# A change to a kernel

A Trainium2 kernel in raw Bass. Each change is traced through the code before it is run; then its result is given, and at the end why.

## The inputs

From the reference program:

~~~python
D_MODEL = 1024
BATCH = 1
SEQ = 512
DEPTH = 2
GRID_W = 64
CTX_LEN = 256
N_EVEN = (DEPTH + 1) // 2
N_ODD = DEPTH // 2
EPS = 1e-6
ROPE_BASE = 10000.0
RET_HEADS = 4
RET_DK = 128
RET_DV = 128
RET_CHUNK = 128
RET_QK = RET_HEADS * RET_DK
RET_VW = RET_HEADS * RET_DV
LRU_WIDTH = 512
LRU_BLOCKS = 8
LRU_BLOCK = LRU_WIDTH // LRU_BLOCKS
LRU_CONV = 4
LRU_C = 8.0
AB_SPLITS = (RET_QK, 2 * RET_QK, 2 * RET_QK + RET_VW, 2 * RET_QK + 2 * RET_VW,
             2 * RET_QK + 2 * RET_VW + LRU_WIDTH)
AB_IN = 2 * RET_QK + 2 * RET_VW + 2 * LRU_WIDTH
AB_MIX = RET_VW + LRU_WIDTH
MLA_HEADS = 16
MLA_NOPE = 64
MLA_ROPE = 32
MLA_V = 64
MLA_Q_RANK = 384
MLA_KV_RANK = 256
MLA_IN = MLA_Q_RANK + MLA_KV_RANK + MLA_ROPE
MLA_Q_BLOCK = 128
MLA_SCALE = (MLA_NOPE + MLA_ROPE) ** -0.5
MOE_GROUPS = 4
MOE_PER_GROUP = 8
MOE_EXPERTS = MOE_GROUPS * MOE_PER_GROUP
MOE_TOPK = 2
MOE_HIDDEN = 512
MOE_BLOCK = 128
kernel_name = 'hybrid_retention_rglru_mla_hmoe_dit'
~~~

The reference program's inputs, by name, type and shape:

~~~text
x: float32 [1, 512, 1024]
c: float32 [1, 1024]
ctx: float32 [1, 256, 1024]
c_ctx: float32 [1024]
ada_w: float32 [2, 1024, 6144]
ada_b: float32 [2, 6144]
norm_g: float32 [2, 2, 1024]
ab_w_in: float32 [1, 1024, 3072]
ab_w_out: float32 [1, 1024, 1024]
ret_decay_logit: float32 [1, 2, 4]
lru_conv_w: float32 [1, 4, 512]
lru_conv_b: float32 [1, 512]
lru_gate_w: float32 [1, 2, 2, 8, 64, 64]
lru_gate_b: float32 [1, 2, 2, 512]
lru_lambda: float32 [1, 2, 512]
mla_w_in: float32 [1, 1024, 672]
mla_q_norm_g: float32 [1, 384]
mla_kv_norm_g: float32 [1, 256]
mla_w_uq: float32 [1, 384, 1536]
mla_w_ukv: float32 [1, 256, 2048]
mla_w_out: float32 [1, 1024, 1024]
moe_group_w: float32 [2, 1024, 4]
moe_group_b: float32 [2, 4]
moe_expert_w: float32 [2, 1024, 32]
moe_expert_b: float32 [2, 32]
moe_w_gate: float32 [2, 32, 1024, 512]
moe_w_up: float32 [2, 32, 1024, 512]
moe_w_down: float32 [2, 32, 512, 1024]
final_norm_g: float32 [1024]
~~~

## The kernel

This version passes the check below. Parts that the changes do not touch are left out, as marked.

~~~python
import math
from contextlib import ExitStack
import numpy as np
import concourse.bass as bass
from concourse import mybir
F32 = mybir.dt.float32
I32 = mybir.dt.int32
ALU = mybir.AluOpType
ACT = mybir.ActivationFunctionType
AX = mybir.AxisListType.X
P = 128
DM = 1024
SEQ = 512
CTX = 256
TOK = CTX + SEQ
DEPTH = 2
KD = DM // P
CT = CTX // P
NT = TOK // P
EPS = 1e-6
ROPE_BASE = 10000.0
GRID_W = 64
RH, RD = 4, 128
LW = 512
LT = LW // P
LB = 64
# ... lines 27 to 32 left out
G, EPG = 4, 8
E = G * EPG
HID = 512
HT_N = HID // P
CAP = P
ROUTES = G + E
BLOCKS = E + 2 * NT - 1
NONE = 4096
class Chain:
    def __init__(self, eng, sem, base=0):
        self.eng, self.sem, self.n = eng, sem, base
    def __call__(self, ins):
        self.n += 1
        ins.then_inc(self.sem, 1)
        self.eng.wait_ge(self.sem, self.n)
class Scope:
    def __init__(self, nc, tag):
        self.nc, self.tag, self.stack, self.sems = nc, tag, ExitStack(), []
# ... lines 51 to 58 left out
    def sb(self, name, shape, dt=F32, side=None):
        return self.stack.enter_context(self.nc.sbuf_tensor(f"{self.tag}_{name}", shape, dt, side=side))
    def ps(self, name, shape, dt=F32):
        return self.stack.enter_context(self.nc.psum_tensor(f"{self.tag}_{name}", shape, dt))
    def sem(self, name):
        self.sems.append(self.nc.alloc_semaphore(f"{self.tag}_{name}"))
        return self.sems[-1]
# ... lines 66 to 68 left out
    V = nc.vector
# ... lines 70 to 75 left out
def constants(nc, c):
    with Scope(nc, "const") as s:
        zeroed, made = s.sem("zeroed"), s.sem("made")
        block = s.block()
        @block.gpsimd
        def _(pool):
            nc.gpsimd.memset(c.ident[:], 0.0).then_inc(zeroed, 1)
            nc.gpsimd.memset(c.ones[:], 1.0).then_inc(zeroed, 1)
            pool.wait_ge(zeroed, 2)
            nc.gpsimd.affine_select(out=c.ident[:], in_=c.ident[:], compare_op=ALU.not_equal, fill=1.0,
                                    base=0, pattern=[[-1, P]], channel_multiplier=1).then_inc(made, 1)
            nc.gpsimd.affine_select(out=c.before[:], in_=c.ones[:], compare_op=ALU.is_gt, fill=0.0,
                                    base=0, pattern=[[1, P]], channel_multiplier=-1).then_inc(made, 1)
            pool.wait_ge(made, 2)
def carve(space):
    used = [0]
    def piece(_name, shape):
        size = math.prod(shape[1:])
        part = space[:, used[0]:used[0] + size]
# ... lines 95 to 99 left out
        return part
    return piece
class RowNorm:
    def __init__(self, nc, c, a, s, t0, x_ready, sb):
        self.nc, self.c, self.a, self.t0, self.x_ready, self.T = nc, c, a, t0, x_ready, NT - t0
        T = self.T
        self.g = sb("ng", [P, DM])
        self.junk = sb("njunk", [P, DM])
        self.ms, self.root, self.rstd, self.tmp = (s.sb(n, [P, T]) for n in ("nms", "nroot", "nrstd", "ntmp"))
        self.eps = s.sb("neps", [P, 1])
        self.g_ready, self.eps_set, self.sq_done, self.root_done = (
            s.sem(n) for n in ("norm_g_ready", "norm_eps_set", "norm_sq_done", "norm_root_done"))
    def square(self, act, t):
        nc, col = self.nc, slice(t, t + 1)
        if t == 0:
            act.wait_ge(self.eps_set, 1)
        self.x_ready(act, t)
        nc.scalar.activation(self.junk[:], self.c.X[:, self.t0 + t, :], ACT.Square,
                             accum_out=self.ms[:, col]).then_inc(self.sq_done, 1)
        act.wait_ge(self.sq_done, t + 1)
        nc.scalar.activation(self.root[:, col], self.ms[:, col], ACT.Sqrt, scale=1.0 / DM,
                             bias=self.eps[:]).then_inc(self.root_done, 1)
    def inverse(self, dve, link, t):
# ... lines 123 to 214 stand in the diff
        act.wait_ge(self.tr_done, 2 * t + 1)
        self.nc.scalar.copy(self.hT[:, 0:4, self.columns(t)], self.tp[0][:]).then_inc(self.ev_act, 1)
    def second_half(self, dve, t):
        if t >= self.ring:
# ... lines 219 to 224 stand in the diff
    link(V.tensor_tensor(tmp, rstd, rstd, ALU.mult))
    link(V.tensor_tensor(tmp, tmp, ms, ALU.mult))
    link(V.tensor_scalar(tmp, tmp, -0.5, 1.5, ALU.mult, ALU.add))
    link(V.tensor_tensor(rstd, rstd, tmp, ALU.mult))
PADL, PADR = CONV // 2, (CONV - 1) // 2
U_CTX = PADL
U_LAT = PADL + CTX + PADR + PADL
U_LEN = U_LAT + SEQ + PADR
def load_rows(eng, c, a, ready):
    for t in range(NT):
        rows = a["ctx"][0, t * P:(t + 1) * P, :] if t < CT else a["x"][0, (t - CT) * P:(t - CT + 1) * P, :]
        eng.dma_start(c.X[:, t, :], rows).then_inc(ready[t], 16)
def ab_project(nc, c, a, k, hT, rows, u, yT, space, gw, rest):
    with Scope(nc, "abp") as s:
        S = 2
# ... lines 240 to 243 left out
        NC = NW + LT
        NB = NC + 4 * LT
# ... lines 246 to 254 left out
        R, I = ([RI[:, (2 * n + i) * TOK:(2 * n + i + 1) * TOK] for i in range(2)] for n in range(2))
# ... lines 256 to 260 left out
        part = carve(rest)
# ... lines 262 to 267 left out
        PER = ROUNDS // DEPTH
# ... lines 269 to 277 left out
        bias0, bias = gt[:, 0:512], part("bias", [P, 512])
        craw = s.sb("craw", [P, 2, KD])
        sT = s.sb("sT", [P, KD, 32])
        scale, shift = s.sb("scale", [P, 2, KD]), s.sb("shift", [P, 2, KD])
        eps = s.sb("eps", [P, 1])
        ms, root, rstd, tmp = (s.sb(n, [P, NT]) for n in ("ms", "root", "rstd", "tmp"))
        ps = [s.ps(f"ps{i}", [P, 512]) for i in range(RB)]
# ... lines 285 to 307 left out
        block = s.block()
# ... lines 309 to 323 left out
        def ada_columns(r):
            l, part = divmod(r, PER)
# ... lines 326 to 328 left out
        def load_bias(eng, r, buf, ready):
            l, cols = ada_columns(r)
            for st in range(2):
                eng.dma_start(bias_rows(buf, st), a["ada_b"][l, cols].rearrange("(j n) -> j n", n=512)).then_inc(ready, 16)
        @block.sync
        def _(sp):
# ... lines 335 to 338 left out
            def ada_chunk(r, kk, buf, ready):
                l, cols = ada_columns(r)
                sp.dma_start(buf, a["ada_w"][l, :, cols].rearrange("(p k) n -> p k n", k=KD)[:, kk, :]).then_inc(ready, 16)
# ... lines 342 to 344 left out
            def clear_slots(b):
                lo = 0 if b >= E else P // 8
                sp.dma_start(c.ys[b * P + lo:(b + 1) * P, :].rearrange("p (a n) -> p a n", a=4),
                             zero[lo:, None, :].to_broadcast([P - lo, 4, DM // 4])).then_inc(z_stored, 16)
# ... lines 349 to 365 left out
            for i in range(len(groups)):
# ... lines 367 to 371 left out
                for n in range(len(ADA_AT)):
                    if ADA_AT[n] == i:
# ... lines 374 to 377 left out
                        if n % KD == KD - 1:
                            r = 1 + n // KD
                            l, cols = ada_columns(r)
# ... lines 381 to 658 left out
    def __init__(self, sync, early, gpsimd, vector, scalar, done):
        self.sync, self.early, self.gpsimd, self.vector, self.scalar, self.done = sync, early, gpsimd, vector, scalar, done
def small_tables(nc, a, k, s, lam, take, dm):
# ... lines 662 to 667 left out
        s.sem(n) for n in ("ready", "io", "e_in", "e_out", "tchain", "lg_ready", "xi_done", "dm_done", "dcols"))
# ... lines 669 to 689 left out
        link = Chain(dve, chain)
        V = nc.vector
# ... lines 692 to 709 left out
        link(V.scalar_tensor_tensor(out=k.sp[:], in0=acc[:], scalar=2.0, in1=z[:], op0=ALU.mult, op1=ALU.add))
# ... lines 711 to 718 left out
    def scalar(act):
# ... lines 720 to 724 left out
        for d in range(2):
            for h in range(RH):
                lg = k.lg[:, d * RH + h:d * RH + h + 1]
# ... lines 728 to 730 left out
def retention(nc, c, a, k, rows, qT, kT, w, w_ready, ms):
    ORDER = (list(range(NT)), list(range(CT))[::-1] + list(range(CT, NT))[::-1])
    with Scope(nc, "ret") as s:
        vz = [s.sb(f"vz{d}", [P, RH, RD]) for d in range(2)]
        st = s.sb("st", [P, 2, NT, RH, RD])
# ... lines 736 to 745 left out
        block = s.block()
        q_t, k_t, v_t = rows[:, 0], rows[:, 1], rows[:, 2]
        @block.sync
        def _(sp):
            sp.dma_start(w, a["ab_w_out"][0].rearrange("(k p) n -> p k n", p=P)).then_inc(w_ready, 16)
            load_rows(sp, c, a, [c.x_ready] * NT)
        @block.gpsimd
        def _(pool):
            for n in range(NT - 1):
                for d in range(2):
# ... lines 756 to 758 left out
                    nc.gpsimd.tensor_tensor(vz[d][:], v_t[:, t].rearrange("p (h e) -> p h e", h=RH),
                                            k.zeta[:, d, :, None].to_broadcast([P, RH, RD]), ALU.mult).then_inc(vz_done, 1)
# ... lines 761 to 820 left out
        def _(dve):
            link = Chain(dve, chain)
            V = nc.vector
            def sum_squares(t):
                dve.wait_ge(squared, t + 1)
                V.tensor_reduce(ms[:, t * RH:(t + 1) * RH], rows[:, 1, t].rearrange("p (h e) -> p h e", e=RD),
                                AX, ALU.add).then_inc(tail, 1)
            for n in range(NT - 1):
                for d in range(2):
# ... lines 830 to 833 left out
                    else:
                        dve.wait_ge(st_done, 2 * n)
                        link(V.tensor_tensor(st[:, d, nxt], st[:, d, t],
                                             k.dec[:, d, :, None].to_broadcast([P, RH, RD]), ALU.mult))
# ... lines 838 to 850 left out
def ab_output(nc, c, a, room, rows, yT, w, w_ready, ms, ew):
    with Scope(nc, "abo") as s:
        rT = rows[:, 2].rearrange("p t n -> p (t n)").rearrange("p (h n) -> p h n", h=RH)
        sg = rows[:, 3]
        used = carve(rows[:, 0:2].rearrange("p a t n -> p (a t n)"))
        tmp = [used(f"tmp{i}", [P, 512]) for i in range(2)]
        root, rstd, tm = (s.sb(n, [P, NT * RH]) for n in ("root", "rstd", "tm"))
        tp = [s.ps(f"tp{i}", [P, RH, P]) for i in range(2)]
        ps = [s.ps(f"ps{i}", [P, 512]) for i in range(4)]
# ... lines 860 to 886 stand in the diff
        @block.scalar
        def _(act):
            act.wait_ge(norm.eps_set, 1)
            nc.scalar.activation(root[:], ms[:], ACT.Sqrt, scale=1.0 / RD, bias=norm.eps[:]).then_inc(root_done, 1)
# ... lines 891 to 903 stand in the diff
            V = nc.vector
            V.memset(norm.eps[:], EPS).then_inc(norm.eps_set, 1)
            dve.wait_ge(root_done, 1)
            rms_rows(V, link, rstd[:], root[:], ms[:], tm[:], RD)
            for t in range(NT):
                link(V.tensor_tensor(ret[:, t].rearrange("p (h e) -> p h e", e=RD),
# ... lines 910 to 931 stand in the diff
                t, half = divmod(n, 2)
                if n >= 4:
                    pe.wait_ge(x_done, n - 3)
                for j in range(RH, KD):
                    nc.tensor.matmul(ps[n % 4][:], yT[:, j - RH, t * P:(t + 1) * P], w[:, j, half * 512:(half + 1) * 512],
                                     start=(j == RH), stop=False)
            def retained(n):
                t, half = divmod(n, 2)
                pe.wait_ge(tr_ev, t + 1)
                for j in range(RH):
# ... lines 942 to 947 stand in the diff
            for t in range(NT):
                pe.wait_ge(r_done, t + 1)
                if t >= 2:
                    pe.wait_ge(tr_ev, t - 1)
                for h in range(RH):
# ... lines 953 to 979 stand in the diff
                     .to_broadcast([P, DM])).then_inc(ready, 16)
PIECE = KD * HID
HOME_ROWS, HOME_W, HOME_Y = 4 * NT * QK, KD * DM, LT * TOK
def ab_layer(nc, c, a, k, home, room):
    with Scope(nc, "ab") as s:
        rows = home[:, 0:HOME_ROWS].rearrange("p (a t n) -> p a t n", a=4, t=NT)
        space = home[:, HOME_ROWS:HOME_ROWS + HOME_W]
        at_y = HOME_ROWS + HOME_W
        yT = home[:, at_y:at_y + HOME_Y].rearrange("p (c n) -> p c n", c=LT)
        gw = home[:, at_y + HOME_Y:].rearrange("p (d c n) -> p d c n", d=2, c=LT)
        with Scope(nc, "abh") as s2:
            u = s2.sb("u", [P, LT, U_LEN])
            ab_project(nc, c, a, k, c.hT, rows, u, yT, space, gw, room[:, k.tables:])
# ... lines 993 to 995 left out
        qT, kT = c.hT[:, 0:RH, :], c.hT[:, RH:2 * RH, :]
        retention(nc, c, a, k, rows, qT, kT, w, w_ready, ms)
        pieces = [home[:, i * PIECE:(i + 1) * PIECE] for i in range(6)]
        ew = ExpertWeights(nc, a, 0, [("g", 0), ("u", 0), ("d", 0)],
# ... lines 1000 to 1003 left out
def mla_inputs(nc, c, a, hT, k):
    L = NT - CT
# ... lines 1006 to 1008 left out
    with Scope(nc, "mlain") as s:
# ... lines 1010 to 1017 left out
        NK = NT
        ms, root, rstd, tmp = (s.sb(n, [P, NK + L]) for n in ("ms", "root", "rstd", "tmp"))
        eps = s.sb("eps", [P, 1])
        cs = s.sb("cs", [P, 2, L, ROPE // 2])
        ps = [s.ps(f"ps{i}", [P, 512]) for i in range(RB)]
        tp = [s.ps(f"tp{i}", [P, 4, P]) for i in range(2)]
        g_ready, mm, sq, root_done, chain, pchain, rows_done, tr, tr_ev, set_, rot, kr_done = (s.sem(n) for n in (
            "g_ready", "mm", "sq", "root_done", "chain", "pchain", "rows_done", "tr", "tr_ev", "set", "rot", "kr_done"))
        evs = [s.sem("ev_act"), s.sem("ev_dve")]
        block = s.block()
# ... lines 1028 to 1035 left out
        def evicted(eng, i):
            eng.wait_ge(evs[i % 2], i // 2 + 1)
# ... lines 1038 to 1050 left out
        def _(sp):
            sp.dma_start(g[:, 0:QR // P], a["mla_q_norm_g"][0].rearrange("(c p) -> p c", p=P),
                         allow_slow_non_contiguous=True).then_inc(g_ready, 16)
            sp.dma_start(g[:, QR // P:], a["mla_kv_norm_g"][0].rearrange("(c p) -> p c", p=P),
                         allow_slow_non_contiguous=True).then_inc(g_ready, 16)
            sp.dma_start(cs[:], a["mla_cs"]).then_inc(g_ready, 16)
            sp.dma_start(k.wkv[:], a["mla_w_ukv"][0].rearrange("(k p) n -> p k n", p=P)).then_inc(k.heads_ready, 16)
            sp.dma_start(k.wq[:], a["mla_w_uq"][0].rearrange("(k p) n -> p k n", p=P)).then_inc(k.heads_ready, 16)
        @block.gpsimd
        def _(pool):
            pool.wait_ge(tr_ev, NT)
# ... lines 1062 to 1080 left out
        def _(pe):
# ... lines 1082 to 1110 left out
            def turned(n, columns):
# ... lines 1112 to 1131 left out
        def _(act):
# ... lines 1133 to 1136 left out
            def square(n, rows, width):
                nc.scalar.activation(junk[:, 0:width], rows, ACT.Square, accum_out=ms[:, n:n + 1]).then_inc(sq, 1)
                act.wait_ge(sq, n + 1)
# ... lines 1140 to 1158 left out
        def _(dve):
# ... lines 1160 to 1166 left out
            def inverse(n, lo, hi, width):
                cols = slice(lo, hi)
                dve.wait_ge(root_done, n)
                rms_rows(V, link, rstd[:, cols], root[:, cols], ms[:, cols], tmp[:, cols], width)
# ... lines 1171 to 1206 left out
def attention(nc, c, a, k):
    L = NT - CT
# ... lines 1209 to 1215 left out
    with Scope(nc, "att") as s:
# ... lines 1217 to 1223 left out
        tp = [s.ps(f"tp{i}", [P, 3, P]) for i in range(2)]
        pv = [s.ps(f"pv{i}", [P, 512]) for i in range(2)]
        sc_done, mx, ex, inv_done, scaled, tr, ev_a, ev_d, pv_done, o_done = (
            s.sem(n) for n in ("sc_done", "mx", "ex", "inv_done", "scaled", "tr", "ev_a", "ev_d", "pv_done", "o_done"))
        block = s.block()
        def place(n):
# ... lines 1230 to 1232 left out
        def _(sp):
            sp.dma_start(k.wo[:], a["mla_w_out"][0].rearrange("(k p) n -> p k n", p=P)).then_inc(k.wo_ready, 16)
            load_gates(sp, c, k.gate, k.gate_ready, 1, 0, 1)
            sp.wait_ge(k.gate_ready, 16)
        @block.tensor
        def _(pe):
# ... lines 1239 to 1262 left out
            for n in range(N):
                if n + 2 < N:
                    scores(n + 2)
                pe.wait_ge(scaled, n + 1)
# ... lines 1267 to 1278 left out
        def _(act):
            def evict(n):
# ... lines 1281 to 1283 left out
                nc.scalar.copy(place(n)[:, 0:3, :], tp[0][:]).then_inc(ev_a, 1)
# ... lines 1285 to 1302 left out
        def _(dve):
# ... lines 1304 to 1310 left out
            def scale(n):
                i = slice(n % R, n % R + 1)
                dve.wait_ge(ex, n + 1)
                V.reciprocal(inv[:, i], tot[:, i]).then_inc(inv_done, 1)
                dve.wait_ge(inv_done, n + 1)
                V.tensor_scalar(pr[n % R], pr[n % R], inv[:, i], None, ALU.mult).then_inc(scaled, 1)
            def evict(n):
# ... lines 1318 to 1320 left out
                V.tensor_copy(place(n)[:, 3:6, :], tp[1][:]).then_inc(ev_d, 1)
            maximum(0)
            for n in range(N):
                if n + 1 < N:
                    maximum(n + 1)
                scale(n)
                if n >= 1:
                    evict(n - 1)
            evict(N - 1)
def mla_output(nc, c, a, k, ew):
    L = NT - CT
    with Scope(nc, "mlao") as s:
        w = k.wo
        oT = k.QT[:, 0:KD, :]
        tmp = [k.cqT[:, i, :] for i in range(2)]
# ... lines 1336 to 1356 stand in the diff
                if n >= 4:
                    pe.wait_ge(x_done, n - 3)
                for j in range(KD):
# ... lines 1360 to 1396 stand in the diff
    k.KT = k.held.sb("KT", [P, AH, TOK], side="right")
    k.cqT = s.sb("cqT", [P, QR // P, SEQ])
    k.ckT = s.sb("ckT", [P, KVR // P, TOK])
    k.V = k.held.sb("V", [P, NT, AH * VD], side="right")
    IN = QR + KVR + ROPE
    k.w_in = k.V[:].rearrange("p t n -> p (t n)")[:, 0:KD * IN].rearrange("p (k n) -> p k n", k=KD)
    k.kv = k.cqT[:].rearrange("p c n -> p (c n)").rearrange("p (t n) -> p t n", t=NT)
    k.kr = s.sb("kr", [P, NT, ROPE])
# ... lines 1405 to 1408 left out
def mla_layer(nc, c, a, k):
    L = NT - CT
    with Scope(nc, "mlak") as s:
        k.gate = s.sb("gate", [P, 1, DM])
        k.gate_ready, k.heads_ready, k.wo_ready = (s.sem(n) for n in ("gate_ready", "heads_ready", "wo_ready"))
        k.q = c.hT[:].rearrange("p k n -> p (k n)").rearrange("p (t n) -> p t n", t=L)
        k.QT = s.sb("QT", [P, AH, L * P])
# ... lines 1416 to 1419 left out
        with Scope(nc, "mlawo") as s1:
# ... lines 1421 to 1423 left out
            ew = ExpertWeights(nc, a, 1, [("g", 0), ("u", 0), ("d", 0), ("g", 1)])
            mla_output(nc, c, a, k, ew)
    return ew
class Routing:
    def __init__(self, gpsimd, tensor, vector, listed):
        self.gpsimd, self.tensor, self.vector, self.listed = gpsimd, tensor, vector, listed
def routing(nc, c, layer, t0, r, s, take, take_low, banks):
    T = NT - t0
    OVB = T * 2 - 1
    STEPS = T - 1
    NB = E + OVB
# ... lines 1435 to 1456 left out
    lps = banks[2][:, 0:NB]
    io_ready, limit_set, m_done, pos_done, chain, hots_done, list_done, listed = (
        s.sem(n) for n in ("io_ready", "limit_set", "m_done", "pos_done", "rchain", "hots_done", "list_done", "listed"))
    def gpsimd(pool):
        def index(out, pattern, base, mult=0):
# ... lines 1462 to 1473 left out
    def tensor(pe):
# ... lines 1475 to 1478 left out
        pe.wait_ge(m_done, 1)
# ... lines 1480 to 1482 left out
        nc.tensor.matmul(cps, c.ones[:], both, start=True, stop=True).then_inc(pos_done, 1)
# ... lines 1484 to 1490 left out
    def vector(dve):
        link = Chain(dve, chain)
        V = nc.vector
# ... lines 1494 to 1507 left out
        link(V.scalar_tensor_tensor(out=e8[3], in0=e8[1], scalar=-1e30, in1=e8[0], op0=ALU.mult, op1=ALU.add))
# ... lines 1509 to 1512 left out
        V.tensor_tensor(both.rearrange("p t e -> p (t e)"), pick[:, 0, :], pick[:, 1, :], ALU.add).then_inc(m_done, 1)
# ... lines 1514 to 1532 left out
        link(V.scalar_tensor_tensor(out=starts, in0=starts, scalar=float(E - 1), in1=ioE,
                                    op0=ALU.add, op1=ALU.subtract))
        of_expert(starts, start)
        link(V.scalar_tensor_tensor(out=blk, in0=nb, scalar=0.0, in1=start, op0=ALU.is_gt, op1=ALU.mult))
# ... lines 1537 to 1544 left out
        link(V.scalar_tensor_tensor(out=row, in0=nb, scalar=-float(CAP), in1=pos, op0=ALU.mult, op1=ALU.add))
# ... lines 1546 to 1549 left out
        link(V.scalar_tensor_tensor(out=r.slot[:, 0:2 * T], in0=blk, scalar=float(CAP), in1=row,
                                    op0=ALU.mult, op1=ALU.add))
# ... lines 1552 to 1562 left out
class ExpertWeights:
    def __init__(self, nc, a, layer, early, freed=(), late=None, y_space=None):
        self.a, self.layer, self.early, self.freed, self.late, self.y_space = a, layer, early, freed, late, y_space
        self.scope = Scope(nc, f"moew{layer}").__enter__()
        self.buf = {}
        self.gu_ready = [self.scope.sem(f"gu_ready{i}") for i in range(SLOTS)]
        self.d_ready = [self.scope.sem(f"d_ready{i}") for i in range(SLOTS)]
        self.h_stored = [self.scope.sem(f"h_stored{i}") for i in range(2)]
        self.place(early)
        for kind, q, space in (*freed, *([late] if late else [])):
            self.buf[kind, q] = space.rearrange("p (k n) -> p k n", k=HT_N if kind == "d" else KD)
    def place(self, pieces):
        for kind, q in pieces:
            shape = [P, HT_N, DM] if kind == "d" else [P, KD, HID]
# ... lines 1577 to 1603 left out
    def __init__(self, sync, gpsimd, tensor, scalar, vector):
        self.sync, self.gpsimd, self.tensor, self.scalar, self.vector = sync, gpsimd, tensor, scalar, vector
def further_blocks(nc, c, a, layer, t0, r, s, buf, before):
    T = NT - t0
    OVB = T * 2 - 1
    wg, wu, wd, idx, spare, xg, xT, sg, h, hT, y, xps, gps, ups, hps, yps = buf
    w_ready, idx_done, x_ready, xtr, xt, gu, sg_done, h_done, htr, ht, down, y_done, stored = (
        s.sem(n) for n in ("m_w_ready", "m_idx_done", "m_x_ready", "m_xtr", "m_xt", "m_gu", "m_sg_done", "m_h_done",
                           "m_htr", "m_ht", "m_down", "m_y_done", "m_stored"))
# ... lines 1613 to 1695 left out
    def __init__(self, weights, rows, stores):
        self.weights, self.rows, self.stores = weights, rows, stores
def experts(nc, c, a, layer, t0, r, w):
    with Scope(nc, f"exp{layer}") as s:
        S = len(w.g)
# ... lines 1701 to 1706 left out
        spare = s.sb("spare", [1, 1])
# ... lines 1708 to 1713 left out
        hT = take("hT", [P, HT_N, P])
# ... lines 1715 to 1722 left out
        x_ready = [s.sem(f"x_ready{i}") for i in range(S)]
# ... lines 1724 to 1738 left out
        block = s.block()
# ... lines 1740 to 1936 left out
                def store(rows):
                    act.wait_ge(y_act, n + 2)
                    act.wait_ge(y_dve, n + 2)
                    act.dma_start(ys[bass.ds(n, 1), 0:rows].rearrange("o p n -> (o p) n"), y[q][0:rows, :]).then_inc(y_free[q], 16)
# ... lines 1941 to 2023 left out
def combine(nc, c, a, layer, t0, r, prefetch=None):
    T = NT - t0
# ... lines 2026 to 2029 left out
        weighed, x_done, chain = s.sem("weighed"), s.sem("x_done"), s.sem("chain")
        gate = s.sb("gate", [P, 1 if t0 else 2, DM])
# ... lines 2032 to 2035 left out
        norm = FinalNorm(nc, c, a, s, t0, tile_done)
        block = s.block()
        @block.sync
        def _(sp):
            load_gates(sp, c, gate, gate_ready, layer, 1, 1 if t0 else 2)
            sp.wait_ge(got[0], 32)
            norm.load(sp)
            if prefetch:
                prefetch(sp)
            norm.store(sp)
# ... lines 2046 to 2098 left out
        def _(pe):
            for t in range(T):
                norm.transpose(pe, t)
def combine_into_mla(nc, c, a, r, m):
    T = NT
    layer = 0
# ... lines 2105 to 2108 left out
        gate = s.sb("gate", [P, 2, DM])
# ... lines 2110 to 2112 left out
        cols = s.sb("cols", [P, 5, KD])
        tp = [s.ps(f"tp{i}", [P, 4, P]) for i in range(4)]
# ... lines 2115 to 2121 left out
        norm = RowNorm(nc, c, a, s, 0, lambda eng, t: eng.wait_ge(x_done, t + 1), s.sb)
        block = s.block()
        @block.sync
        def _(sp):
            for st in range(2):
                sp.dma_start(laid[2 * st * KD:(2 * st + 2) * KD, :],
                             c.mods[st, 1, 0:2 * DM].rearrange("(k p) -> k p", p=P)).then_inc(laid_ready, 16)
            sp.dma_start(laid[4 * KD:, :], a["norm_g"][1, 0].rearrange("(k p) -> k p", p=P)).then_inc(laid_ready, 16)
            load_gates(sp, c, gate, gate_ready, layer, 1, 2)
            sp.wait_ge(got[0], 32)
            load_w_in(sp, a, m)
# ... lines 2133 to 2199 left out
            def inverse(t):
                col = slice(t, t + 1)
                dve.wait_ge(norm.root_done, t + 1)
                V.reciprocal(norm.rstd[:, col], norm.root[:, col]).then_inc(inverted, 1)
# ... lines 2204 to 2283 left out
    def __init__(self, nc, c, a, s, t0, x_ready):
        super().__init__(nc, c, a, s, t0, x_ready, s.sb)
        self.o = s.sb("o", [P, self.T, DM])
        self.o_done, self.stored = s.sem("o_done"), s.sem("stored")
# ... lines 2288 to 2290 left out
    def store(self, sp):
        for t in range(self.T):
            sp.wait_ge(self.o_done, t + 1)
            sp.dma_start(self.c.out[0, t * P:(t + 1) * P, :], self.o[:, t, :]).then_inc(self.stored, 16)
        sp.wait_ge(self.stored, 16 * self.T)
    def prepare(self, dve):
        self.nc.vector.memset(self.eps[:], EPS).then_inc(self.eps_set, 1)
        dve.wait_ge(self.g_ready, 16)
    def scale(self, dve, link, t):
        self.inverse(dve, link, t)
        self.nc.vector.scalar_tensor_tensor(out=self.o[:, t, :], in0=self.c.X[:, self.t0 + t, :],
                                            scalar=self.rstd[:, t:t + 1], in1=self.g[:],
                                            op0=ALU.mult, op1=ALU.mult).then_inc(self.o_done, 1)
    def shift(self, pool, t):
        pass
    transpose = first_half = shift
    def second_half(self, eng, t, copy):
        pass
# ... lines 2309 to 2311 left out
    c.mods = nc.dram_tensor("mods", (2, DEPTH, 6 * DM), F32, kind="Internal").ap()
    c.h_rows = nc.dram_tensor("h_rows", (TOK, DM), F32, kind="Internal").ap()
# ... lines 2314 to 2316 left out
        c.X = s.sb("X", [P, NT, DM])
        c.hT = s.sb("hT", [P, KD, TOK])
        c.lg = s.sb("lg", [P, NT, ROUTES])
        c.ident, c.ones, c.before = (s.sb(n, [P, P]) for n in ("ident", "ones", "before"))
        c.x_ready = s.sem("x_ready")
# ... lines 2322 to 2328 left out
                k.sp = s1.sb("sp", [P, 2 * RH + 2 * LT])
                k.lg = s1.sb("lg", [P, 2 * RH])
# ... lines 2331 to 2375 left out
~~~

## The check

Each version is built for the chip and then run in the instruction-level simulator with its race detector on. The run must end, and the outputs must be finite and agree with the reference within bounds. A version can fail by a data race, a semaphore race, a deadlock, NaN or inf, wrong values, a read of memory that it has not written, or a refusal by the build. The simulator fills memory that was never written with NaN and refuses most reads of bytes that still belong to an earlier tile.

## Change 1, to the kernel above

~~~diff
--- before.py
+++ after.py
@@ -123,92 +123,100 @@
         col = slice(t, t + 1)
         dve.wait_ge(self.root_done, t + 1)
         refined_rsqrt(self.nc, link, self.rstd[:, col], self.root[:, col], self.ms[:, col], self.tmp[:, col])
-class NormModulate(RowNorm):
-    def __init__(self, nc, c, a, s, layer, sub, t0, x_ready, h_out, h_stored, sb, logits, hT, ring):
-        super().__init__(nc, c, a, s, t0, x_ready, sb)
+class NormRoute(RowNorm):
+    def __init__(self, nc, c, a, s, layer, sub, t0, x_half, h_out, h_stored, sb, logits, side, hT, ring):
+        super().__init__(nc, c, a, s, t0, lambda eng, t: x_half(eng, 2 * t + 1), sb)
         self.layer, self.sub, self.h_out, self.h_stored, self.hT, self.ring = layer, sub, h_out, h_stored, hT, ring
         self.HB = len(h_stored)
         self.streams = range(1 if t0 else 2)
-        self.mb = sb("nmb", [P, len(self.streams), 2, DM])
+        S = len(self.streams)
+        self.mb = sb("nmb", [P, S, 2, DM])
         self.h = sb("nh", [P, self.HB, DM])
         self.tp = [s.ps(f"ntp{i}", [P, 4, P]) for i in range(2)]
-        self.lps = logits
+        self.lps, self.bps = logits, side[:, 0:S * ROUTES]
         self.rw = sb("nrw", [P, KD, ROUTES])
         self.rb = sb("nrb", [P, ROUTES])
-        self.rw_ready, self.lg_done, self.lg_out = (s.sem(n) for n in ("rw_ready", "lg_done", "lg_out"))
+        self.rows_w = sb("nrows_w", [P, KD, ROUTES])
+        self.cols = sb("ncols", [P, S, KD])
+        self.part = sb("npart", [P, S, ROUTES])
+        self.bias = sb("nbias", [P, S, ROUTES])
         self.m_ready, self.m_done, self.scaled, self.h_done, self.tr_done, self.ev_act, self.ev_dve = (
             s.sem(n) for n in ("norm_m_ready", "norm_m_done", "norm_scaled", "norm_h_done", "norm_tr_done", "norm_ev_act", "norm_ev_dve"))
+        self.rw_ready, self.lg_done, self.lg_out, self.part_done, self.bias_sum, self.bias_done, self.cols_ready = (
+            s.sem(n) for n in ("rw_ready", "lg_done", "lg_out", "part_done", "bias_sum", "bias_done", "cols_ready"))
+    def stream(self, t):
+        return 1 if self.t0 + t < CT else 0
     def columns(self, t):
         return slice(t % self.ring * P, (t % self.ring + 1) * P)
     def load(self, sp):
-        self.load_gains(sp)
-        self.load_shift_scale(sp)
-    def load_gains(self, sp):
-        sp.dma_start(self.g[:], self.a["norm_g"][self.layer, self.sub:self.sub + 1, :]
+        a, layer = self.a, self.layer
+        sp.dma_start(self.g[:], a["norm_g"][layer, self.sub:self.sub + 1, :]
                      .to_broadcast([P, DM])).then_inc(self.g_ready, 16)
-    def load_shift_scale(self, sp):
         for st in self.streams:
             sp.dma_start(self.mb[:, st].rearrange("p r n -> p (r n)"),
-                         self.c.mods[st, self.layer:self.layer + 1, self.sub * 3 * DM:(self.sub * 3 + 2) * DM]
+                         self.c.mods[st, layer:layer + 1, self.sub * 3 * DM:(self.sub * 3 + 2) * DM]
                          .to_broadcast([P, 2 * DM])).then_inc(self.m_ready, 16)
-    def load_router(self, sp):
-        a, layer = self.a, self.layer
-        sp.dma_start(self.rw[:, :, 0:G], a["moe_group_w"][layer].rearrange("(k p) n -> p k n", p=P)).then_inc(self.rw_ready, 16)
-        sp.dma_start(self.rw[:, :, G:], a["moe_expert_w"][layer].rearrange("(k p) n -> p k n", p=P)).then_inc(self.rw_ready, 16)
-        sp.dma_start(self.rb[:, 0:G], a["moe_group_b"][layer:layer + 1, :].to_broadcast([P, G])).then_inc(self.rw_ready, 16)
-        sp.dma_start(self.rb[:, G:], a["moe_expert_b"][layer:layer + 1, :].to_broadcast([P, E])).then_inc(self.rw_ready, 16)
-    def logits(self, pe, t):
-        if t == 0:
-            pe.wait_ge(self.rw_ready, 64)
-        pe.wait_ge(self.ev_act, t + 1)
-        pe.wait_ge(self.ev_dve, t + 1)
-        for k in range(KD):
-            last = self.nc.tensor.matmul(self.lps[:, t, :], self.hT[:, k, self.columns(t)], self.rw[:, k, :],
-                                         start=(k == 0), stop=(k == KD - 1))
-        last.then_inc(self.lg_done, 1)
-    def logits_out(self, dve):
+        for st in self.streams:
+            sp.dma_start(self.cols[:, st], self.c.mods[st, layer, self.sub * 3 * DM:(self.sub * 3 + 1) * DM]
+                         .rearrange("(p k) -> p k", k=KD)).then_inc(self.cols_ready, 16)
+        for part, name in ((slice(0, G), "moe_group"), (slice(G, ROUTES), "moe_expert")):
+            n = part.stop - part.start
+            sp.dma_start(self.rw[:, :, part], a[name + "_w"][layer].rearrange("(k p) n -> p k n", p=P)).then_inc(self.rw_ready, 16)
+            sp.dma_start(self.rows_w[:, :, part], a[name + "_w"][layer].rearrange("(p k) n -> p k n", k=KD)).then_inc(self.cols_ready, 16)
+            sp.dma_start(self.rb[:, part], a[name + "_b"][layer:layer + 1, :].to_broadcast([P, n])).then_inc(self.rw_ready, 16)
+    def prepare(self, dve, link, eps=True):
+        V = self.nc.vector
+        S = len(self.streams)
+        if eps:
+            V.memset(self.eps[:], EPS).then_inc(self.eps_set, 1)
+        dve.wait_ge(self.g_ready, 16)
+        dve.wait_ge(self.m_ready, 16 * S)
+        for st in self.streams:
+            V.scalar_tensor_tensor(out=self.mb[:, st, 1, :], in0=self.mb[:, st, 1, :], scalar=1.0,
+                                   in1=self.g[:], op0=ALU.add, op1=ALU.mult).then_inc(self.m_done, 1)
+        dve.wait_ge(self.cols_ready, 16 * (S + 2))
+        for st in self.streams:
+            product = self.h[:, 0, 0:KD * ROUTES].rearrange("p (k n) -> p k n", k=KD)
+            link(V.tensor_tensor(product, self.rows_w[:], self.cols[:, st, :, None].to_broadcast([P, KD, ROUTES]), ALU.mult))
+            last = V.tensor_reduce(self.part[:, st, :], product.rearrange("p k n -> p n k"), AX, ALU.add)
+            link(last) if st + 1 < S else last.then_inc(self.part_done, 1)
+        dve.wait_ge(self.m_done, S)
+    def spread_bias(self, pe):
+        pe.wait_ge(self.part_done, 1)
+        self.nc.tensor.matmul(self.bps, self.c.ones[:], self.part[:].rearrange("p s n -> p (s n)"),
+                              start=True, stop=True).then_inc(self.bias_sum, 1)
+    def take_bias(self, dve):
+        S = len(self.streams)
+        dve.wait_ge(self.bias_sum, 1)
         dve.wait_ge(self.rw_ready, 64)
-        dve.wait_ge(self.lg_done, self.T)
-        self.nc.vector.tensor_tensor(self.c.lg[:, 0:self.T, :], self.lps,
-                                     self.rb[:, None, :].to_broadcast([P, self.T, ROUTES]), ALU.add).then_inc(self.lg_out, 1)
+        self.nc.vector.tensor_tensor(self.bias[:], self.bps.rearrange("p (s n) -> p s n", s=S),
+                                     self.rb[:, None, :].to_broadcast([P, S, ROUTES]), ALU.add).then_inc(self.bias_done, 1)
+    def scale(self, dve, t, half):
+        cols = slice(half * 512, (half + 1) * 512)
+        if half == 0 and t >= self.HB:
+            dve.wait_ge(self.h_stored[t % self.HB], 16 * (t // self.HB))
+        if half == 0 and t == 0:
+            dve.wait_ge(self.part_done, 1)
+        self.nc.vector.tensor_tensor(self.h[:, t % self.HB, cols], self.c.X[:, self.t0 + t, cols],
+                                     self.mb[:, self.stream(t), 1, cols], ALU.mult).then_inc(self.scaled, 1)
+    def shift(self, dve, t):
+        dve.wait_ge(self.tr_done, 2 * t + 2)
+        self.nc.vector.scalar_tensor_tensor(out=self.h[:, t % self.HB, :], in0=self.h[:, t % self.HB, :],
+                                            scalar=self.rstd[:, t:t + 1], in1=self.mb[:, self.stream(t), 0, :],
+                                            op0=ALU.mult, op1=ALU.add).then_inc(self.h_done, 1)
     def store(self, eng, t):
         eng.wait_ge(self.h_done, t + 1)
         eng.dma_start(self.h_out[(self.t0 + t) * P:(self.t0 + t + 1) * P, :],
                       self.h[:, t % self.HB, :]).then_inc(self.h_stored[t % self.HB], 16)
-    def prepare(self, dve, eps=True):
-        V = self.nc.vector
-        if eps:
-            V.memset(self.eps[:], EPS).then_inc(self.eps_set, 1)
-        dve.wait_ge(self.g_ready, 16)
-        dve.wait_ge(self.m_ready, 16 * len(self.streams))
-        for st in self.streams:
-            V.scalar_tensor_tensor(out=self.mb[:, st, 1, :], in0=self.mb[:, st, 1, :], scalar=1.0,
-                                   in1=self.g[:], op0=ALU.add, op1=ALU.mult).then_inc(self.m_done, 1)
-        dve.wait_ge(self.m_done, len(self.streams))
-    def scale(self, dve, link, t):
-        self.inverse(dve, link, t)
-        st = 1 if self.t0 + t < CT else 0
-        if t >= self.HB:
-            dve.wait_ge(self.tr_done, 2 * (t - self.HB) + 2)
-            dve.wait_ge(self.h_stored[t % self.HB], 16 * (t // self.HB))
-        self.nc.vector.scalar_tensor_tensor(out=self.h[:, t % self.HB, :], in0=self.c.X[:, self.t0 + t, :],
-                                            scalar=self.rstd[:, t:t + 1], in1=self.mb[:, st, 1, :],
-                                            op0=ALU.mult, op1=ALU.mult).then_inc(self.scaled, 1)
-    def shift(self, pool, t):
-        st = 1 if self.t0 + t < CT else 0
-        pool.wait_ge(self.scaled, t + 1)
-        h = self.h[:, t % self.HB, :]
-        self.nc.gpsimd.tensor_add(h, h, self.mb[:, st, 0, :]).then_inc(self.h_done, 1)
-    def transpose(self, pe, t):
-        pe.wait_ge(self.h_done, t + 1)
-        for half in range(2):
-            if t >= 1:
-                pe.wait_ge(self.ev_dve if half else self.ev_act, t)
-            for j in range(4):
-                k = 4 * half + j
-                last = self.nc.tensor.transpose(self.tp[half][:, j, :], self.h[:, t % self.HB, k * P:(k + 1) * P],
-                                                self.c.ident[:])
-            last.then_inc(self.tr_done, 1)
+    def transpose(self, pe, t, half):
+        pe.wait_ge(self.scaled, 2 * t + half + 1)
+        if t >= 1:
+            pe.wait_ge(self.ev_dve if half else self.ev_act, t)
+        for j in range(4):
+            k = 4 * half + j
+            last = self.nc.tensor.transpose(self.tp[half][:, j, :], self.h[:, t % self.HB, k * P:(k + 1) * P],
+                                            self.c.ident[:])
+        last.then_inc(self.tr_done, 1)
     def first_half(self, act, t):
         if t >= self.ring:
             act.wait_ge(self.lg_done, t - self.ring + 1)
@@ -219,6 +227,54 @@
             dve.wait_ge(self.lg_done, t - self.ring + 1)
         dve.wait_ge(self.tr_done, 2 * t + 2)
         self.nc.vector.tensor_copy(self.hT[:, 4:8, self.columns(t)], self.tp[1][:]).then_inc(self.ev_dve, 1)
+    def logits(self, pe, t):
+        if t == 0:
+            pe.wait_ge(self.rw_ready, 64)
+        else:
+            pe.wait_ge(self.lg_out, t)
+        pe.wait_ge(self.ev_act, t + 1)
+        pe.wait_ge(self.ev_dve, t + 1)
+        for k in range(KD):
+            last = self.nc.tensor.matmul(self.lps[:, t, :], self.hT[:, k, self.columns(t)], self.rw[:, k, :],
+                                         start=(k == 0), stop=(k == KD - 1))
+        last.then_inc(self.lg_done, 1)
+    def logits_out(self, dve, t):
+        if t == 0:
+            dve.wait_ge(self.bias_done, 1)
+        dve.wait_ge(self.lg_done, t + 1)
+        self.nc.vector.scalar_tensor_tensor(out=self.c.lg[:, t, :], in0=self.lps[:, t, :], scalar=self.rstd[:, t:t + 1],
+                                            in1=self.bias[:, self.stream(t), :], op0=ALU.mult, op1=ALU.add).then_inc(self.lg_out, 1)
+def mixer_out(norm, dve, link, add):
+    T = norm.T
+    for t in range(T):
+        for half in range(2):
+            add(t, half)
+            norm.scale(dve, t, half)
+            if t >= 1 and half == (0 if t + 1 == T else 1):
+                norm.second_half(dve, t - 1)
+                norm.inverse(dve, link, t - 1)
+                norm.shift(dve, t - 1)
+                if t == 1:
+                    norm.take_bias(dve)
+                if t >= 2:
+                    norm.logits_out(dve, t - 2)
+    norm.second_half(dve, T - 1)
+    norm.inverse(dve, link, T - 1)
+    norm.logits_out(dve, T - 2)
+    norm.logits_out(dve, T - 1)
+    norm.shift(dve, T - 1)
+def mixer_squares(norm, act, store):
+    T = norm.T
+    for t in range(T):
+        if t >= 1 and t + 1 == T:
+            norm.first_half(act, t - 1)
+            store(act, t - 1)
+        norm.square(act, t)
+        if t >= 1 and t + 1 < T:
+            norm.first_half(act, t - 1)
+            store(act, t - 1)
+    norm.first_half(act, T - 1)
+    store(act, T - 1)
 def rms_rows(V, link, rstd, root, ms, tmp, width):
     link(V.reciprocal(rstd, root))
     link(V.tensor_scalar(ms, ms, 1.0 / width, EPS, ALU.mult, ALU.add))
@@ -860,27 +916,28 @@
         chain, root_done, r_done, tr, tr_ev, mm, x_done, gate_ready = (
             s.sem(n) for n in ("chain", "root_done", "r_done", "tr", "tr_ev", "mm", "x_done", "gate_ready"))
         logits = tp[0][:].rearrange("p h n -> p (h n)")[:, 0:NT * ROUTES].rearrange("p (t n) -> p t n", t=NT)
+        side = tp[1][:].rearrange("p h n -> p (h n)")
         place = carve(room)
         gate = place("gate", [P, 2, DM])
         HR = 2
         turned = carve(c.hT[:].rearrange("p k n -> p (k n)"))
         hT = turned("hT", [P, KD, HR * P])
-        homes = {"njunk": used, "nh": used, "nrw": place, "nrb": place, "nmb": turned}
+        homes = {"njunk": used, "nh": used, "nmb": turned}
+        homes.update({name: place for name in ("nrw", "nrb", "nrows_w", "ncols", "npart", "nbias")})
         def home(name, shape):
             if name == "ng":
                 return rows[:, 1].rearrange("p t n -> p (t n)")[:, NT * QK - DM:]
             if name == "nmb":
                 return turned(name, [P, math.prod(shape[1:])]).rearrange("p (s r n) -> p s r n", s=2, r=2)
             return homes[name](name, shape)
-        norm = NormModulate(nc, c, a, s, 0, 1, 0, lambda eng, t: eng.wait_ge(x_done, 2 * t + 2), c.h_rows,
-                            ew.h_stored, home, logits, hT, HR)
+        norm = NormRoute(nc, c, a, s, 0, 1, 0, lambda eng, n: eng.wait_ge(x_done, n + 1), c.h_rows,
+                         ew.h_stored, home, logits, side, hT, HR)
         block = s.block()
         ret = rows[:, 0]
         @block.sync
         def _(sp):
             load_gates(sp, c, gate, gate_ready, 0, 0, 2)
             norm.load(sp)
-            norm.load_router(sp)
             ew.load_early(sp)
             sp.wait_ge(mm, 2 * NT)
             ew.load_freed(sp)
@@ -891,13 +948,7 @@
             for t in range(NT):
                 act.wait_ge(tr, t + 1)
                 nc.scalar.copy(rT[:, :, t * P:(t + 1) * P], tp[t % 2][:]).then_inc(tr_ev, 1)
-            for t in range(NT):
-                norm.square(act, t)
-                if t >= 1:
-                    norm.store(act, t - 1)
-                    norm.first_half(act, t - 1)
-            norm.store(act, NT - 1)
-            norm.first_half(act, NT - 1)
+            mixer_squares(norm, act, norm.store)
         @block.vector
         def _(dve):
             link = Chain(dve, chain)
@@ -910,22 +961,10 @@
                                      ret[:, t].rearrange("p (h e) -> p h e", e=RD),
                                      rstd[:, t * RH:(t + 1) * RH, None].to_broadcast([P, RH, RD]), ALU.mult))
                 V.tensor_tensor(ret[:, t], ret[:, t], sg[:, t], ALU.mult).then_inc(r_done, 1)
-            norm.prepare(dve, eps=False)
+            norm.prepare(dve, link, eps=False)
             dve.wait_ge(c.x_ready, 16 * NT)
             dve.wait_ge(gate_ready, 32)
-            for t in range(NT):
-                if t >= 1:
-                    norm.scale(dve, link, t - 1)
-                add_gated(nc, dve, link, c, gate, t, 0, ps, tmp, mm, x_done)
-                if t >= 1:
-                    norm.second_half(dve, t - 1)
-            norm.scale(dve, link, NT - 1)
-            norm.second_half(dve, NT - 1)
-            norm.logits_out(dve)
-        @block.gpsimd
-        def _(pool):
-            for t in range(NT):
-                norm.shift(pool, t)
+            mixer_out(norm, dve, link, lambda t, half: add_gated(nc, dve, link, c, gate, t, half, 0, ps, tmp, mm, x_done))
         @block.tensor
         def _(pe):
             def recurrent(n):
@@ -942,6 +981,15 @@
                     last = nc.tensor.matmul(ps[n % 4][:], rT[:, j, t * P:(t + 1) * P], w[:, j, half * 512:(half + 1) * 512],
                                             start=False, stop=(j == RH - 1))
                 last.then_inc(mm, 1)
+            def turned_over(t):
+                if t >= 1:
+                    for half in range(2):
+                        norm.transpose(pe, t - 1, half)
+                if t == 1:
+                    pe.wait_ge(tr_ev, NT)
+                    norm.spread_bias(pe)
+                if t >= 2:
+                    norm.logits(pe, t - 2)
             pe.wait_ge(w_ready, 16)
             for n in range(4):
                 recurrent(n)
@@ -953,27 +1001,27 @@
                     last = nc.tensor.transpose(tp[t % 2][:, h, :], ret[:, t, h * RD:(h + 1) * RD], c.ident[:])
                 last.then_inc(tr, 1)
             for t in range(NT):
+                last = t + 1 == NT
                 for n in (2 * t, 2 * t + 1):
                     if n >= 4:
                         recurrent(n)
+                    if last and n % 2:
+                        turned_over(t)
                     retained(n)
-                if t >= 1:
-                    norm.transpose(pe, t - 1)
-                if t == 2:
-                    pe.wait_ge(tr_ev, NT)
-                if t >= 2:
-                    norm.logits(pe, t - 2)
+                if not last:
+                    turned_over(t)
+            norm.transpose(pe, NT - 1, 0)
             norm.logits(pe, NT - 2)
-            norm.transpose(pe, NT - 1)
+            norm.transpose(pe, NT - 1, 1)
             norm.logits(pe, NT - 1)
-def add_gated(nc, dve, link, c, gate, t, t0, ps, tmp, mm, x_done):
+def add_gated(nc, dve, link, c, gate, t, half, t0, ps, tmp, mm, x_done):
     st = 1 if t0 + t < CT else 0
-    for half in range(2):
-        n = 2 * t + half
-        cols = slice(half * 512, (half + 1) * 512)
-        dve.wait_ge(mm, n + 1)
-        link(nc.vector.tensor_tensor(tmp[n % 2][:], ps[n % len(ps)][:], gate[:, st, cols], ALU.mult))
-        nc.vector.tensor_tensor(c.X[:, t0 + t, cols], c.X[:, t0 + t, cols], tmp[n % 2][:], ALU.add).then_inc(x_done, 1)
+    n = 2 * t + half
+    cols = slice(half * 512, (half + 1) * 512)
+    dve.wait_ge(mm, n + 1)
+    link(nc.vector.tensor_tensor(tmp[n % 2][:], ps[n % len(ps)][:], gate[:, st, cols], ALU.mult))
+    nc.vector.tensor_tensor(c.X[:, t0 + t, cols], c.X[:, t0 + t, cols], tmp[n % 2][:], ALU.add).then_inc(x_done, 1)
+    dve.wait_ge(x_done, n + 1)
 def load_gates(sp, c, gate, ready, layer, sub, streams):
     for st in range(streams):
         sp.dma_start(gate[:, st], c.mods[st, layer:layer + 1, (sub * 3 + 2) * DM:(sub * 3 + 3) * DM]
@@ -1336,21 +1384,28 @@
         ps = [s.ps(f"ps{i}", [P, 512]) for i in range(4)]
         mm, x_done, chain = (s.sem(n) for n in ("mm", "x_done", "chain"))
         logits = s.ps("logits", [P, L, ROUTES])[:]
+        side = s.ps("side", [P, ROUTES])[:]
         spare = carve(k.QT[:, AH // 2:].rearrange("p h n -> p (h n)"))
-        norm = NormModulate(nc, c, a, s, 1, 1, CT, lambda eng, t: eng.wait_ge(x_done, 2 * t + 2), c.h_rows,
-                            ew.h_stored,
-                            lambda name, shape: spare(name, shape) if name in ("nmb", "nh") else s.sb(name, shape),
-                            logits, c.hT, L)
+        norm = NormRoute(nc, c, a, s, 1, 1, CT, lambda eng, n: eng.wait_ge(x_done, n + 1), c.h_rows, ew.h_stored,
+                         lambda name, shape: spare(name, shape) if name in ("nmb", "nh") else s.sb(name, shape),
+                         logits, side, c.hT, L)
         block = s.block()
         @block.sync
         def _(sp):
             norm.load(sp)
-            norm.load_router(sp)
             ew.load_early(sp)
             for t in range(L):
                 norm.store(sp, t)
         @block.tensor
         def _(pe):
+            def turned_over(t):
+                if t >= 1:
+                    for e in range(2):
+                        norm.transpose(pe, t - 1, e)
+                if t == 1:
+                    norm.spread_bias(pe)
+                if t >= 2:
+                    norm.logits(pe, t - 2)
             pe.wait_ge(k.wo_ready, 16)
             for n in range(2 * L):
                 t, half = divmod(n, 2)
@@ -1360,37 +1415,20 @@
                     last = nc.tensor.matmul(ps[n % 4][:], oT[:, j, t * P:(t + 1) * P], w[:, j, half * 512:(half + 1) * 512],
                                             start=(j == 0), stop=(j == KD - 1))
                 last.then_inc(mm, 1)
-                if half and t >= 1:
-                    norm.transpose(pe, t - 1)
-                if half and t >= 2:
-                    norm.logits(pe, t - 2)
+                if half == (0 if t + 1 == L else 1):
+                    turned_over(t)
+            norm.transpose(pe, L - 1, 0)
             norm.logits(pe, L - 2)
-            norm.transpose(pe, L - 1)
+            norm.transpose(pe, L - 1, 1)
             norm.logits(pe, L - 1)
         @block.scalar
         def _(act):
-            for t in range(L):
-                norm.square(act, t)
-                if t >= 1:
-                    norm.first_half(act, t - 1)
-            norm.first_half(act, L - 1)
+            mixer_squares(norm, act, lambda act, t: None)
         @block.vector
         def _(dve):
             link = Chain(dve, chain)
-            norm.prepare(dve)
-            for t in range(L):
-                if t >= 1:
-                    norm.scale(dve, link, t - 1)
-                add_gated(nc, dve, link, c, k.gate, t, CT, ps, tmp, mm, x_done)
-                if t >= 1:
-                    norm.second_half(dve, t - 1)
-            norm.scale(dve, link, L - 1)
-            norm.second_half(dve, L - 1)
-            norm.logits_out(dve)
-        @block.gpsimd
-        def _(pool):
-            for t in range(L):
-                norm.shift(pool, t)
+            norm.prepare(dve, link)
+            mixer_out(norm, dve, link, lambda t, half: add_gated(nc, dve, link, c, k.gate, t, half, CT, ps, tmp, mm, x_done))
 def mla_buffers(s):
     k = Box()
     k.held = Scope(s.nc, "mlakv").__enter__()
~~~

### Trace

1. The diff in order.
   - `NormRoute` replaces `NormModulate`. It adds `rows_w`, `cols`, `part` and `bias`, and the semaphores `part_done`, `bias_sum`, `bias_done` and `cols_ready`.
   - `load` absorbs the router loads and adds the `cols` and `rows_w` DMAs.
   - `prepare` now forms a product in `self.h[:, 0, 0:KD * ROUTES]` and reduces it into `part`. `spread_bias` and `take_bias` turn `part` into `bias` through a PSUM `side` region.
   - `scale` works by halves and without rstd. `shift` moves from GpSimd to VectorE. `transpose` works by halves. `logits` and `logits_out` run per tile, with `lg_out` counting tiles.
   - `mixer_out` and `mixer_squares` set the new VectorE and ScalarE orders.
   - `ab_output`: `side` is `tp[1]`, new names go to `place`, the GpSimd block goes, and PE gains `turned_over`.
   - `add_gated` does one half and waits `x_done`.
   - `mla_output`: a new `side` bank and the same orders.

2. PSUM banks. `ab_output` holds `tp` 2, `ps` 4 and `ntp` 2, which is 8. `mla_output` holds `ps` 4, `logits` 1, `side` 1 and `ntp` 2, also 8. Both fit the eight banks that the Trainium skill's PSUM page gives.

3. Can PE write the logits bank while VectorE reads it? `logits(t)` waits `lg_out` >= t, so `logits_out(t-1)` has finished. `logits_out(t)` waits `lg_done` t+1. For t = 1: PE waits `lg_out` 1, writes, raises `lg_done` to 2, then VectorE reads. The two alternate strictly. Reuse of `tp[0]` and `tp[1]` follows `pe.wait_ge(tr_ev, NT)` at t == 1, so ScalarE's copies have ended. `take_bias` waits `bias_sum` 1, and nothing writes `side` afterwards.

4. Does the last trip deadlock (T = 6, t = 5)?
   - PE: retained(10), recurrent(11) (`x_done` 8, add 7 done), then `turned_over(5)`: transposes of tile 4 need `scaled` 10 from trip 4. `logits(3)` needs `lg_out` 3, from `logits_out(2)` in trip 4, and `ev_act`, `ev_dve` 4. Then retained(11).
   - VectorE: add(10), `scale(5,0)` with `h_stored[1]` >= 32 (stores 1 and 3), `second_half(4)` at `tr_done` 10, `inverse(4)` at `root_done` 5, `shift(4)`, `logits_out(3)` at `lg_done` 4. Then add(11), which needs `mm` 12.
   - ScalarE: first_half(4), store(4) at `h_done` 5, square(5) at `x_done` 12.
   - The tail: `transpose(5,0)`, `logits(4)` at `lg_out` 4, `transpose(5,1)` at `scaled` 12. `logits(5)` waits `lg_out` 5; `logits_out(4)` waits `lg_done` 5, which `logits(4)` gives. Every wait has an earlier source, so no cycle appears.

5. Does `shift` read `h` before `scale` has landed, both being on VectorE? `shift(t)` waits `tr_done` 2t+2, and those transposes waited `scaled` 2t+2, so both halves are written and also read by PE. `rstd` comes through `link`. The removed GpSimd block carried only the `scaled` wait, and this chain replaces it.

6. Slot reuse of `h` with HB = 2. `scale(2,0)` waits `h_stored[0]` >= 16, from store(0) after `h_done` 1. At trip 1, `shift(0)` is issued in half 1, before trip 2. The old transposes are covered by `shift`'s `tr_done` wait. Closed.

7. The arithmetic: the logits are (X·m1)·W, then times rstd, plus shift·W plus rb. The `ones` matmul sums the per-partition parts over all partitions. `cols` and `rows_w` both use the `(p k)` split, so their products pair the same model index. The sum is right.

8. Where does `self.h` live in `ab_output`, now that `prepare` writes it early?
   - `used = carve(rows[:, 0:2]...)` starts at `rows[:, 0]`, and `ret = rows[:, 0]`. With NT = 6 and QK = 512, `ret` is elements 0 to 3072 of that flat space.
   - The pieces in the order created: `tmp0` 0–512, `tmp1` 512–1024, then `RowNorm.__init__` takes `njunk` 1024–2048 (`ng` is placed elsewhere). `nmb` goes to `turned`; `nh`, shape [P, 2, 1024], takes 2048–4096.
   - KD * ROUTES = 8 * 36 = 288, so `product` in slot 0 is 2048–2336. Since 4 * 512 = 2048, that is `ret[:, 4]`, columns 0 to 288.

9. Who else uses `ret[:, 4]` then? PE transposes it: `nc.tensor.transpose(tp[t % 2][:, h, :], ret[:, t, h * RD:(h + 1) * RD], ...)` after `r_done` 5. For t = 4, heads 0, 1 and 2 read columns 0–128, 128–256 and 256–384, all touched by the product.

10. Does a wait put that read before the product's write? VectorE's order is: the six `r_done` increments, then `norm.prepare(dve, link, eps=False)`.
    - Waits in `prepare` before the product: `g_ready` 16, `m_ready` 32, `cols_ready` 64. All are raised by SP DMAs in `load`, which follows `load_gates` with no wait on `tr` or `tr_ev`.
    - `link` waits only on VectorE's own `chain`.
    - `c.x_ready`, `gate_ready` and the first `mm` wait come after `prepare`.
    - PE reaches t = 4 only after `r_done` 5 and `tr_ev` 3, which depend on ScalarE's copies. VectorE waits on none of these.
    So the read of `ret[:, 4]` by PE and the write of `product` by VectorE are unordered.

11. Was the region protected for the other tenants? `tmp` is first written after `mm` 1, and PE issues retained(0) after all six transposes. By the TensorE page of the Trainium skill matmuls complete in program order, so `mm` 1 implies that `ret` has been read. `scale` likewise comes after an add. Only the product write precedes the first `mm` wait.

12. The same write in `mla_output`: `spare` is `k.QT[:, AH // 2:]`, heads 8 to 15, while `oT = k.QT[:, 0:KD, :]` is heads 0 to 7. That place is disjoint from what PE reads there.

13. Weighing. The orders, banks and counts of steps 2 to 7 hold. The overlap of steps 8 to 10 has no ordering wait on any schedule, so a race detector should report it even if PE happens to read first. The forecast is a data race on `ret[:, 4]` in `ab_output`, between PE's transpose and the product in `prepare`.

Verdict before the run: it fails with a data race (chance of passing: 4 in 100).

### Result

The version failed with a data race.

~~~text
RaceCondition: Single-core race (core 0)
READ(home_pieces) without proper synchronization with prior op WRITE(home_pieces) which is DVE instruction #251, but this READ is only synchronized with DVE instructions through #244.
Prior Instruction I-2412 : DVE TensorTensor wait:S[abo_chain]>=14 out=[dt.float32@home_pieces_set+2048:[[24576, 128], [1, 288]]] in=[dt.float32@home_room_set+2372:[[3072, 128], [1, 288]], dt.float32@home_room_set+2668:[[3072, 128], [1, 8], [0, 36]]] op=AluOpType.mult  update:S[abo_chain]++1
Current Instruction I-2660 :  PE Matmult wait:S[abo_tr_ev]>=3 out=[dt.float32@abo_tp0_set:[[512, 128], [1, 128]]] in=[dt.float32@all_ident_set:[[128, 128], [1, 128]], dt.float32@home_pieces_set+2048:[[24576, 128], [1, 128]]] start_tensor_calc=True stop_tensor_calc=True is_transpose=True tile_size=(128, 128) tile_position=(0, 0) 
~~~

## Trying a fix

Steps 8 to 10 found this fault. The write is I-2412, the second stream's product at `home_pieces_set+2048`, 288 wide. The read is I-2660, PE's transpose of `ret[:, 4]`, head 0, which waits only for `abo_tr_ev` 3. VectorE needs a wait for all `NT` counts of `tr` before `prepare`.

~~~diff
--- before.py
+++ after.py
@@ -962,4 +962,5 @@
                                      rstd[:, t * RH:(t + 1) * RH, None].to_broadcast([P, RH, RD]), ALU.mult))
                 V.tensor_tensor(ret[:, t], ret[:, t], sg[:, t], ALU.mult).then_inc(r_done, 1)
+            dve.wait_ge(tr, NT)
             norm.prepare(dve, link, eps=False)
             dve.wait_ge(c.x_ready, 16 * NT)
~~~

Each tile's last transpose raises `tr`, so `NT` counts place every read of `ret` before the product. No cycle appears: VectorE has already issued all six `r_done` increments, and the transposes need otherwise only `w_ready` and ScalarE's copies. No space is added, and `mla_output` keeps its product clear of `oT`. The remaining risk is a second fault in the new orders or in left-out lines, such as another use of `room`. Chance of passing: 85 in 100.

The patched version passed the check.

The run confirms that ordering the product after PE's transposes is enough; the patched version was not run on a chip. It cures the fault. "waits only for `abo_tr_ev` 3" is false: `pe.wait_ge(r_done, t + 1)` also stands before it. "all `NT` counts" is more than needed: the product touches `ret[:, 4]`, so 5 suffice. Given up is `prepare`'s overlap with the transposes; a wait just before the product would also order it, but `prepare` is shared with `mla_output`, which has no `tr`.

## Why change 1 failed

The rule is the message's: a read must be synchronised with the prior write. The simulator met the write first; the kernel needs the old `ret[:, 4]` to be read first, so the wait belongs on the write. Before the change, the first write of `h` came in `scale`, after an `mm` wait, and PE issues the first `mm` increment after all six tiles' transposes of `ret`.

A chip could be harmed: the Trainium skill's overview says engines run in parallel, ordered only by semaphores, so tile 4 could be transposed from the product's values.

The trace in hindsight. Steps 8 to 10 decided it, and they hold: the offset 2048, the width 288, and no wait on PE's reads before the product. Recounted: 8 * 36 = 288; `cols_ready` 16 * (2 + 2) = 64; eight banks in both functions; `h_stored[1]` >= 32 at t = 5.

Step 1 is loose: `logits` already ran per tile before the change, and only `logits_out` is new in that. Step 10 is loose in one clause: of the two waits it names, only `tr_ev` 3 depends on ScalarE's copies, while `r_done` 5 is VectorE's own increment.

The orders of steps 3 to 6 are supported by the patched version, which keeps those lines and passed; this settles the deadlock doubt of step 4 in the simulator. The bank counts and the place of the product in `mla_output` were closed from printed lines.

To carry over. When a preparation step newly uses a buffer as scratch before that buffer's usual first write, work out which bytes it shares by its carve and check that the new write is ordered, by a direct wait or through a later one as with `mm` 1, after the last reads of those bytes by the earlier tenant.
